# A change to a kernel

A Trainium2 kernel in Tile for eight cores. Each change is traced through the code before it is run; then its result is given, and at the end why.

## The inputs

From the reference program:

~~~python
D_MODEL = 1024
BATCH = 1
SEQ = 512
DEPTH = 2
GRID_W = 64
CTX_LEN = 256
HEAD_DIM = 64
BRANCH_W = 256
N_BRANCH = 4
A_Q_HEADS = 4
A_KV_HEADS = 2
D_Q_HEADS = 4
D_KV_HEADS = 2
FNET_GROUPS = 4
SGU_GROUPS = 4
GROUP_W = 64
CHUNK = 128
Q_BLOCK = 128
WINDOW = 128
ROPE_BASE = 10000.0
EPS = 1e-6
KV_W = 128
IN_SIZES = (BRANCH_W, KV_W, KV_W, BRANCH_W,
            BRANCH_W, KV_W, KV_W, BRANCH_W,
            BRANCH_W, BRANCH_W,
            BRANCH_W, BRANCH_W, BRANCH_W)
IN_W = 9 * BRANCH_W + 4 * KV_W
kernel_name = "hybrid_prefix_dit_block"
_drawn_inputs = setup_float32
def setup_float32(seed: int = 0) -> dict:
    key = jax.random.key(0)
    ks = jax.random.split(key, 24)
    f32 = jnp.float32
    nrm = lambda k, shape, s: jax.random.normal(k, shape, f32) * s
    return {
        'x': nrm(ks[0], (BATCH, SEQ, D_MODEL), 1.0),
        'c': nrm(ks[1], (BATCH, D_MODEL), 1.0),
        'ctx': nrm(ks[2], (BATCH, CTX_LEN, D_MODEL), 1.0),
        'c_ctx': nrm(ks[3], (D_MODEL,), 1.0),
        'norm_w': 1.0 + nrm(ks[4], (DEPTH, D_MODEL), 0.02),
        'w_ada': nrm(ks[5], (DEPTH, D_MODEL, 3 * D_MODEL), 0.5 * D_MODEL ** -0.5),
        'b_ada': nrm(ks[6], (DEPTH, 3 * D_MODEL), 0.02),
        'w_in': nrm(ks[7], (DEPTH, D_MODEL, IN_W), D_MODEL ** -0.5),
        'qn_a': 1.0 + nrm(ks[8], (DEPTH, HEAD_DIM), 0.02),
        'kn_a': 1.0 + nrm(ks[9], (DEPTH, HEAD_DIM), 0.02),
        'qn_d': 1.0 + nrm(ks[10], (DEPTH, HEAD_DIM), 0.02),
        'kn_d': 1.0 + nrm(ks[11], (DEPTH, HEAD_DIM), 0.02),
        'sink_d': nrm(ks[12], (DEPTH, D_Q_HEADS), 0.5),
        'w_fnet': nrm(ks[13], (DEPTH, FNET_GROUPS, GROUP_W, GROUP_W), GROUP_W ** -0.5),
        'w_sp': nrm(ks[14], (DEPTH, SGU_GROUPS, CHUNK, CHUNK), CHUNK ** -0.5),
        'b_sp': 1.0 + nrm(ks[15], (DEPTH, SGU_GROUPS, CHUNK), 0.02),
        'w_br': nrm(ks[16], (DEPTH, N_BRANCH, BRANCH_W, D_MODEL), BRANCH_W ** -0.5),
        'w_merge': nrm(ks[17], (DEPTH, D_MODEL, N_BRANCH * D_MODEL), D_MODEL ** -0.5),
        'b_merge': nrm(ks[18], (DEPTH, N_BRANCH * D_MODEL), 0.02),
        'w_out': nrm(ks[19], (DEPTH, D_MODEL, D_MODEL), D_MODEL ** -0.5),
    }
def setup_float32(seed=0):
    import zlib
    import numpy as np
    out = dict(_drawn_inputs(seed))
    spreads = {}
    factors = {'ctx': 5.779,
     'norm_w': 8.0,
     'b_ada': 3.632,
     'qn_a': 8.0,
     'kn_a': 8.0,
     'qn_d': 8.0,
     'kn_d': 8.0,
     'sink_d': 8.0,
     'b_sp': 8.0,
     'b_merge': 8.0}
    for name, (base, spread) in spreads.items():
        noise = np.random.default_rng([zlib.crc32(name.encode()), seed]).standard_normal(out[name].shape)
        drawn = base * np.exp(spread * noise) if base else spread * noise
        out[name] = jnp.asarray(drawn.astype(out[name].dtype))
    for name, factor in factors.items():
        out[name] = (out[name] * factor).astype(out[name].dtype)
    return out
def setup_inputs():
    return {k: jnp.asarray(v).astype(jnp.bfloat16) for k, v in setup_float32(0).items()}
~~~

## The kernel

This version passes the check below. Parts that the changes do not touch are left out, as marked.

~~~python
import numpy as np
import ml_dtypes
import concourse.bass as bass
from concourse import mybir
from contextlib import ExitStack
BF = mybir.dt.bfloat16
F16 = mybir.dt.float16
F32 = mybir.dt.float32
ACT = mybir.ActivationFunctionType
ALU = mybir.AluOpType
AX = mybir.AxisListType
GROUPS = [list(range(8))]
# ... lines 13 to 22 left out
def _tables():
# ... lines 24 to 31 left out
    tok = np.arange(512)
    inv = 10000.0 ** (-np.arange(16, dtype=np.float64) / 16)
    ar = (tok // 64)[None, :] * inv[:, None]
    ac = (tok % 64)[None, :] * inv[:, None]
# ... lines 36 to 70 left out
def kernel(tc, ins, outs):
    with ExitStack() as es:
        es.enter_context(tc.manual_schedule())
        _body(tc, ins, outs, es)
def _body(tc, ins, outs, es):
    nc = tc.nc
    out = outs[0]
    mm = nc.tensor.matmul
    act = nc.scalar.activation
    V_ = nc.vector
# ... lines 81 to 83 left out
    P = es.enter_context(tc.sbuf_pool(name="persist", bufs=1))
    W = es.enter_context(tc.sbuf_pool(name="work", bufs=1))
# ... lines 86 to 88 left out
    def ld(dst, src, eng=None):
        i = (eng or nc.sync).dma_start(out=dst, in_=src)
        if gate[0] is not None:
            tc.add_manual_dep(i.ins, gate[0].ins.name, SYNC, reason="load behind an exchange")
        return i
    def load(name, shape, dt, src, eng=None):
        t = P.tile(shape, dt, name=name)
        ld(t[:], src, eng)
        return t
    def psbig():
        return big.tile([128, 1024], F32, name="bigt")
    def pssm():
        return smp.tile([128, 512], F32, name="smt")
    def psga():
        return ga.tile([128, 512], F32, name="gat")
    owed = {}
    def bcast(cc, i, o, a, **kw):
        inc = owed.pop(i, 0) + cc.remote_dma_broadcast_einops(o, a, remote_sem=cc.sems[i], **kw)
        return lambda *aps: cc.wait_inc(cc.sems[i], inc, acquire=list(aps))
    def bcast_more(cc, i, o, a, **kw):
        owed[i] = owed.get(i, 0) + cc.remote_dma_broadcast_einops(o, a, remote_sem=cc.sems[i], **kw)
    crow = P.tile([16, 128], BF, name="crow")
    ld(crow[0:8, :], ins["c"][0].rearrange("(k p) -> k p", p=128), nc.scalar)
    ld(crow[8:16, :], ins["c_ctx"][:].rearrange("(k p) -> k p", p=128), nc.gpsimd)
    vecs = P.tile([22, 128], BF, name="vecs")
    ld(vecs[0:6, :], ins["b_ada"][:, :].rearrange("l (j p) -> (l j) p", p=128), nc.scalar)
    ld(vecs[6:22, :], ins["norm_w"][:, :].rearrange("l (j p) -> (l j) p", p=128), nc.scalar)
# ... lines 116 to 118 left out
    def load_wada(l, n):
        t = P.tile([128, 8, 384], BF, name="wada")
        v = ins["w_ada"][l].rearrange("(k p) f -> p k f", p=128)
        s = 8 // n
        for h in range(n):
            ld(t[:, s * h:s * h + s, :], v[:, s * h:s * h + s, :])
        wada[l] = t
    load_wada(0, 2)
    xtm = P.tile([128, 6, 1024], BF, name="xtm")
    for m in range(4):
        ld(xtm[:, m, :], ins["x"][0, 128 * m:128 * m + 128, :], nc.gpsimd if m % 2 else nc.sync)
# ... lines 130 to 134 left out
    def load_win(l, lo, hi):
        if win[l] is None:
            if l == 0:
                win[l] = P.tile([128, 8, 448], BF, name="win0")
            else:
                win[l] = P.tile([128, 6, 1024], BF, name="xtm")[:].rearrange("p m c -> p (m c)")[:, 0:3584].rearrange("p (k f) -> p k f", k=8)
        v = ins["w_in"][l].rearrange("(k p) f -> p k f", p=128)
# ... lines 142 to 153 left out
        for dst, off, n in parts[lo:hi]:
            ld(win[l][:, :, dst:dst + n], v[:, :, bass.ds(off, n)])
    load_win(0, 0, 2)
    eps = P.tile([128, 1], F32, name="eps")
    V_.memset(eps[:], 1e-6)
# ... lines 159 to 164 left out
    blk = P.tile([128, 128], BF, name="blk")
    V_.memset(blk[:], 0.0)
    V_.memset(blk[0:64, 0:64], 1.0 / 64)
    V_.memset(blk[64:128, 64:128], 1.0 / 64)
    eye_h = P.tile([128, 128], F16, name="eye_h")
    modt = [P.tile([128, 24, 2], F32, name=f"mod{l}") for l in range(2)]
# ... lines 171 to 173 left out
    def send_hx(cc, i, h, half):
        s = slice(4 * half, 4 * half + 4)
        bcast(cc, i, Hx[:, s].rearrange("p k (r t) -> p k r t", r=8), h[:, s, :], repeat="R p k t -> S p k R t")(Hx[:, s])
    def send_hc(cc, i, h):
        bcast(cc, i, Hc[:].rearrange("p k (r t) -> p k r t", r=8), h[:], repeat="R p k t -> S p k R t")(Hc[:])
    PARTS = ((64, 0), (32, 1))
    cca = tc.collective(replica_groups=GROUPS, shared_outs=[modt[0][:]], sems=1, stream="a")
    cc = cca.__enter__()
    pc = pssm()
    mm(pc[:, 0:16], lhsT=crow[:], rhs=eye_b[0:16, 0:16], start=True, stop=True)
    th = W.tile([128, 16], F32, name="th")
    V_.tensor_scalar(out=th[:], in0=pc[:, 0:16], scalar1=-1.0, scalar2=80.0, op0=ALU.mult, op1=ALU.min)
    act(out=th[:], in_=th[:], func=ACT.Exp)
    V_.tensor_scalar(out=th[:], in0=th[:], scalar1=1.0, scalar2=None, op0=ALU.add)
# ... lines 188 to 190 left out
    pw = psga()
    for _ in range(8):
        mm(pw[:], lhsT=warm[:, 0:128], rhs=warm[:], start=True, stop=True)
    pv_ = pssm()
# ... lines 195 to 197 left out
    def keep_warm(n):
        pw = psga()
        for _ in range(n):
            mm(pw[:], lhsT=warm[:, 0:128], rhs=warm[:], start=True, stop=True)
    acol = [None, None]
    def mod_own(l):
        pm = psga()
        for k in range(8):
            for j in range(3):
                mm(pm[:, 2 * j:2 * j + 2], lhsT=wada[l][:, k, 128 * j:128 * j + 128], rhs=scT[:, k::8],
                   start=(k == 0 and j == 0), stop=(k == 7), skip_group_check=True)
        mine = W.tile([128, 3, 2], F32, name="modmine")
        i = V_.tensor_add(mine[:], pm[:, 0:6].rearrange("p (j c) -> p j c", c=2), vt[:, 3 * l:3 * l + 3].unsqueeze(2).to_broadcast([128, 3, 2]))
        return mine, i
    def mod_send(cc, i, l, mine):
        bcast(cc, i, modt[l][:].rearrange("p (R j) c -> p R (j c)", R=8), mine[:].rearrange("p j c -> p (j c)"), repeat="R p f -> S p R f")(modt[l][:])
    def mod_send_more(cc, i, l, mine):
        bcast_more(cc, i, modt[l][:].rearrange("p (R j) c -> p R (j c)", R=8), mine[:].rearrange("p j c -> p (j c)"), repeat="R p f -> S p R f")
    def mod_cols(l):
        a = P.tile([128, 8, 2], F32, name=f"acol{l}")
        V_.scalar_tensor_tensor(out=a[:], in0=modt[l][:, 8:16, :], scalar=1.0, in1=vt[:, 6 + 8 * l:14 + 8 * l].unsqueeze(2).to_broadcast([128, 8, 2]),
                                op0=ALU.add, op1=ALU.mult)
        acol[l] = a
    class Norm:
        def __init__(self, T, j):
            self.T, self.j = T, j
            self.sq = W.tile([128, 8, T], BF, name=f"sq{j}")
            self.rs = W.tile([128, T], F32, name=f"rs{j}")
# ... lines 226 to 232 stand in the diff
                self.ps = pssm() if self.j == 0 else psga()
            for k in range(4 * half, 4 * half + 4):
                mm(self.ps[:, 0:self.T], lhsT=ones[:], rhs=self.sq[:, k, :], start=(k == 0), stop=(k == 7))
        def rstd(self):
# ... lines 237 to 275 stand in the diff
    vec2 = P.tile([14, 128], BF, name="vec2")
    ld(vec2[0:8, :], ins["b_merge"][:, :].rearrange("l (j p) -> (l j) p", p=128), nc.gpsimd)
    ld(vec2[8:10, 0:64], ins["qn_a"][:, :], nc.gpsimd)
    ld(vec2[8:10, 64:128], ins["kn_a"][:, :], nc.gpsimd)
    ld(vec2[10:12, 0:64], ins["qn_d"][:, :], nc.gpsimd)
    ld(vec2[10:12, 64:128], ins["kn_d"][:, :], nc.gpsimd)
    ld(vec2[12:14, :], ins["b_sp"][:, bass.ds(grp, 1), :].rearrange("l o p -> (l o) p"))
    keep_warm(8)
    mod_cols(0)
    turn = [0]
    def evac(j, k, src, on_act):
        if on_act:
            act(out=H[j][:, k, :], in_=src, func=ACT.Identity, scale=acol[0][:, k, j:j + 1], bias=modt[0][:, k, j:j + 1])
        else:
            V_.tensor_scalar(out=H[j][:, k, :], in0=src, scalar1=acol[0][:, k, j:j + 1], scalar2=modt[0][:, k, j:j + 1], op0=ALU.mult, op1=ALU.add)
    def turned_x(k):
        ps = (psga, psga, pssm, psbig)[k % 4]()
        for m in range(4):
            mm(ps[:, 128 * m:128 * m + 128], lhsT=xh[:, m, 128 * k:128 * k + 128], rhs=eye_b[:], start=True, stop=True)
        evac(0, k, ps[:, 0:512], k % 2)
    def turned_c(k, p0, p1):
        def at(i):
            return (p0, p1)[i // 2][:, 256 * (i % 2):256 * (i % 2) + 256]
        for i in range(4):
            for m in range(2):
                mm(at(i)[:, 128 * m:128 * m + 128], lhsT=xh[:, 4 + m, 128 * (k + i):128 * (k + i) + 128], rhs=eye_b[:], start=True, stop=True)
        return lambda i, on_act=False: evac(1, k + i, at(i), on_act)
    qT = P.tile([128, 768], F16, name="qT")
    kT = P.tile([128, 768], F16, name="kT")
    nc.gpsimd.memset(qT[64:128, :], 0.0)
    nc.gpsimd.memset(kT[64:128, :], 0.0)
    nc.gpsimd.memset(kT[96:97, :], 64.0)
    wmg = [None, None]
    def load_wmg(l):
        t = P.tile([128, 8, 512], BF, name=f"wmg{l}")
        v = ins["w_merge"][l].rearrange("(k p) f -> p k f", p=128)
        for h in range(4):
            ld(t[:, 2 * h:2 * h + 2, :], v[:, 2 * h:2 * h + 2, :])
        wmg[l] = t
    wbr = [None, None]
    wout = [None, None]
    def load_wbr(l):
        t = P.tile([128, 8, 1024], BF, name="wbr")
        v = ins["w_br"][l].rearrange("b w d -> (b w) d")
        ad = v[0:512, :].rearrange("(R j q) d -> j R q d", R=8, j=4, q=16)
        for j in range(4):
            ld(t[:, j, :], ad[j])
        for b in (2, 3):
            bc = v[256 * b:256 * b + 256, :].rearrange("(R j q) d -> j R q d", R=8, j=2, q=16)
            for j in range(2):
                ld(t[:, 2 * b + j, :], bc[j])
        wbr[l] = t
    def load_wout(l, n=8):
        t = P.tile([128, 8, 1024], BF, name="wout")
        v = ins["w_out"][l].rearrange("(k p) f -> p k f", p=128)
        wout[l] = t
        def part(lo, hi):
            for h in range(lo, hi):
                ld(t[:, h, :], v[:, h, :])
        part(0, n)
        return lambda: part(n, 8)
    ld(qT[64:68, :], tabs["qfar"][bass.ds(pid * 4, 4), :])
    ld(kT[64:68, :], tabs["kfar"][:, :])
    sk8 = P.tile([128, 2, 4], BF, name="sk8")
    ld(sk8[:], ins["sink_d"][:, :].rearrange("(o l) h -> o l h", o=1).to_broadcast([128, 2, 4]))
    xin = P.tile([96, 1024], BF, name="xin")
    load_wmg(0)
    ld(xin[0:64, :], ins["x"][0, bass.ds(pid * 64, 64), :])
    ld(xin[64:96, :], ins["ctx"][0, bass.ds(pid * 32, 32), :])
    load_wada(1, 4)
    wsp = P.tile([128, 2, 128], BF, name="wsp")
    ld(wsp[:], ins["w_sp"][:, bass.ds(grp, 1), :, :].rearrange("l o p q -> p (l o) q"))
    wfn = P.tile([64, 2, 32], BF, name="wfn")
    ld(wfn[:], ins["w_fnet"][:, bass.ds(grp, 1), :, bass.ds((pid % 2) * 32, 32)].rearrange("l o p q -> p (l o) q"))
    dftx = P.tile([128, 2, 4, 512], F16, name="dftx")
    dfv = tabs["dftx"][:, :].rearrange("p (a m n) -> p a m n", a=2, m=4)
    for a in range(2):
        for m in range(2):
            ld(dftx[:, a, 2 * m:2 * m + 2, :], dfv[:, a, 2 * m:2 * m + 2, :])
    dftc = P.tile([128, 2, 2, 256], F16, name="dftc")
    ld(dftc[:], tabs["dftc"][:, :].rearrange("p (a m n) -> p a m n", a=2, m=2))
# ... lines 357 to 362 left out
    wcol, skc, wspT, cw = [], [], [None, None], [None, None]
# ... lines 364 to 370 left out
    g0 = []
    def tables_qk():
        pv2 = psga()
# ... lines 374 to 377 left out
        V_.tensor_scalar(out=wc[:], in0=vt[:, 30:32], scalar1=sel32[:, 1:2], scalar2=sel32[:, 7:8], op0=ALU.mult, op1=ALU.mult)
        V_.tensor_scalar(out=wt_[:], in0=vt[:, 32:34], scalar1=sel32[:, 0:1], scalar2=sel32[:, 7:8], op0=ALU.mult, op1=ALU.mult)
        V_.tensor_add(wc[:], wc[:], wt_[:])
        for l in range(2):
            wcol.append(wc[:, l:l + 1])
    def tables_sink():
        t4 = W.tile([128, 2, 4], F32, name="t4")
        s_ = P.tile([128, 2, 1], F32, name="skc")
        G_.tensor_mul(t4[:], sk8[:], sel32[:, 2:6].unsqueeze(1).to_broadcast([128, 2, 4]))
        G_.tensor_add(t4[:, :, 0:2], t4[:, :, 0:2], t4[:, :, 2:4])
        G_.tensor_add(s_[:], t4[:, :, 0:1], t4[:, :, 1:2])
        G_.tensor_add(s_[:], s_[:], sel32[:, 6:7].unsqueeze(1).to_broadcast([128, 2, 1]))
        for l in range(2):
            skc.append(s_[:, l])
# ... lines 392 to 400 left out
    def proj(dst, w, c0, j, ks=range(8)):
        for k in ks:
            mm(dst, lhsT=w[:, k, c0:c0 + 128], rhs=H[j][:, k, :], start=(k == 0), stop=(k == 7))
    YR = [None, None]
    GR = [None, None]
    class Gates:
        def __init__(self, l, j, cc, sem0):
            self.l, self.j, self.T = l, j, 64 if j == 0 else 32
            self.Gt = W.tile([128, 4, 8, self.T], BF, name=f"Gt{j}")
            self.cc, self.sem0 = cc, sem0
# ... lines 411 to 413 left out
        def _run(self):
            l, j, T = self.l, self.j, self.T
            for c in range(4):
                if j == 0:
                    ps = psga()
                    dst = ps[:]
                else:
                    ps = psga()
# ... lines 422 to 426 left out
                if self.held is None:
                    self.out(c, dst)
                else:
                    self.held.append((c, dst))
                yield
        def out(self, c, dst):
            self.last = act(out=self.Gt[:, c], in_=dst.rearrange("p (s t) -> p s t", s=8), func=ACT.Tanh, scale=0.5, bias=hbm[:, 4 * self.l + c:4 * self.l + c + 1])
            bcast(self.cc, self.sem0 + c, GR[self.j][:, c], self.Gt[:, c], rearrange="R p S f -> S p R f")(GR[self.j][:, c], *self.also.pop(c, ()))
        def release(self):
            for c, dst in self.held:
                self.out(c, dst)
            self.held = None
        def fill(self, n):
            for _ in range(n):
                if next(self.gen, "end") == "end":
                    return
    class Merge:
        def __init__(self, l, j, Z):
            self.l, self.j, self.T, self.Z = l, j, 64 if j == 0 else 32, Z
        def y(self, c, ps, o0):
            l, j, T = self.l, self.j, self.T
            Y = YR[j]
            first = [o0 == 0, o0 == 0]
            def one(b, hh, lhsT, rhs, stop):
                o = 512 * (b % 2) + o0 + T * (2 * (b // 2) + hh)
                mm(ps[:, o:o + T], lhsT=lhsT, rhs=rhs, start=first[b % 2], stop=stop, skip_group_check=True)
                first[b % 2] = False
            for hh in range(2):
                d0 = 512 * hh + 128 * c
                for b in (2, 3):
                    for q in range(2):
                        one(b, hh, wbr[l][:, 2 * b + q, d0:d0 + 128], Y[:, 2 * b + q, :], q == 1)
            for hh in range(2):
                d0 = 512 * hh + 128 * c
                for q in range(4):
                    for b in range(2):
                        one(b, hh, wbr[l][64 * b:64 * b + 64, q, d0:d0 + 128], Y[64 * b:64 * b + 64, q, :], q == 3)
        def gate1(self, c):
            V_.tensor_scalar(out=GR[self.j][:, c], in0=GR[self.j][:, c], scalar1=1.0, scalar2=None, op0=ALU.add)
        def gatemul(self, c, ps, o0, through=False, split=False):
# ... lines 467 to 469 left out
            if split:
                ye = W.tile([128, 2, 2 * T], F16, name="yes")
                act(out=ye[:].rearrange("p s f -> p (s f)"), in_=ps[:, o0:o0 + 4 * T], func=ACT.Copy)
                V_.tensor_mul(pr[:, 1], g[:, 1], ps[:, 512 + o0:512 + o0 + 4 * T].rearrange("p (s f) -> p s f", s=2))
                V_.tensor_mul(pr[:, 0], g[:, 0], ye[:])
            elif through:
                ye = W.tile([128, 2, 2, 2 * T], F16, name=f"ye{c % 2}")
                act(out=ye[:].rearrange("p b s f -> p b (s f)"), in_=ps[:].rearrange("p (b f) -> p b f", b=2)[:, :, o0:o0 + 4 * T], func=ACT.Copy)
# ... lines 478 to 483 left out
        def pair(self, c, ps):
            T = 32
# ... lines 486 to 498 left out
    class Layer:
        def __init__(self, l):
            self.l, self.w, self.so = l, win[l], 0
            self.sq = W.tile([128, 768], BF, name="qsq")
# ... lines 503 to 507 left out
            self.mx = W.tile([128, 6], F32, name="mx")
            self.m16 = W.tile([128, 6], F16, name="m16")
            self.es = W.tile([128, 6], F32, name="es")
            self.den = W.tile([128, 6], F32, name="den")
            self.on = W.tile([128, 6, 64], F16, name="on")
            self.oc = W.tile([128, 6, 32], BF, name="oc")
            self.Gs = W.tile([128, 768], BF, name="Gs")
        def square(self, a, b):
            act(out=self.sq[:, a:b], in_=self.qk[:, a:b], func=ACT.Square)
        def sums(self, a, b):
            mm(self.ss[:, a + self.so:b + self.so], lhsT=blk[:], rhs=self.sq[:, a:b], start=True, stop=True)
        def rstd(self, a, b):
            act(out=self.rq[:, a:b], in_=self.ss[:, a + self.so:b + self.so], func=ACT.Ln, bias=eps[:])
            act(out=self.rq[:, a:b], in_=self.rq[:, a:b], func=ACT.Exp, scale=-0.5)
        def normed(self, a, b):
            V_.scalar_tensor_tensor(out=self.qn[:, a:b], in0=self.qk[:, a:b], scalar=wcol[self.l], in1=self.rq[:, a:b], op0=ALU.mult, op1=ALU.mult)
        def rot(self, pr):
            self.pr = pr
            mm(pr[:, 0:512], lhsT=ctab[:, T_ROT:T_ROT + 128], rhs=self.qn[:, 0:512], start=True, stop=True)
        def rope(self):
# ... lines 528 to 531 left out
            V_.tensor_add(kT[0:64, 0:512], t1[64:128, :], t2[64:128, :])
            V_.tensor_add(qT[0:64, 0:512], t1[0:64, :], t2[0:64, :])
        def ctx_norm(self, dst, p0, src):
            p = slice(p0, p0 + 64)
            V_.scalar_tensor_tensor(out=dst[0:64, 512:768], in0=src[p, :], scalar=wcol[self.l][p, :], in1=self.rq[p, 512:768], op0=ALU.mult, op1=ALU.mult)
        def tok(self, g, c0=0, c1=192, between=None, ps=None):
            ps = pssm() if ps is None else ps
            n = c1 - c0
            for m2 in range(2):
                if m2 == 1 and between is not None:
                    between()
                for k in range(8):
                    mm(ps[:, 192 * m2:192 * m2 + n], lhsT=htile(2 * g + m2, k), rhs=self.w[:, k, 256 + c0:256 + c1], start=(k == 0), stop=(k == 7))
            act(out=RAW[:, 2 * g:2 * g + 2, c0:c1], in_=ps[:, 0:384].rearrange("p (m c) -> p m c", m=2)[:, :, 0:n], func=ACT.Copy)
# ... lines 546 to 550 left out
        def silu_a(self, ps, a, b):
            act(out=self.zt[:, a:b], in_=ps, func=ACT.Tanh, scale=0.5)
        def silu_v(self, ps, a, b):
            V_.scalar_tensor_tensor(out=self.zs[:, a:b], in0=self.zt[:, a:b], scalar=1.0, in1=ps, op0=ALU.add, op1=ALU.mult)
        def smax(self, i):
            ps = psbig()
            lo = 0
            q = qT[:, 128 * i:128 * i + 128]
            if i < 4:
                mm(ps[:, 0:512], lhsT=q, rhs=kT[:, 0:512], start=True, stop=False)
                if i > 0:
                    mm(ps[:, 128 * (i - 1):128 * i], lhsT=eye_h[:], rhs=mask[:, 0:128], start=False, stop=(i == 3))
                if i < 3:
                    mm(ps[:, 128 * (i + 1):128 * (i + 2)], lhsT=eye_h[:], rhs=mask[:, 128:256], start=False, stop=True)
            else:
                lo = 512
            mm(ps[:, 512:768], lhsT=q, rhs=kT[:, 512:768], start=True, stop=True)
            V_.reduce_max(self.mx[:, i:i + 1], ps[:, lo:768], axis=AX.X)
        def smax_x(self, i):
            ps = psbig()
            q = qT[:, 128 * i:128 * i + 128]
            mm(ps[:, 0:512], lhsT=q, rhs=kT[:, 0:512], start=True, stop=False)
            if i > 0:
                mm(ps[:, 128 * (i - 1):128 * i], lhsT=eye_h[:], rhs=mask[:, 0:128], start=False, stop=(i == 3))
# ... lines 575 to 588 stand in the diff
            for i in range(lo, hi):
                o = 128 * (i - base)
                mm(pm[96:97, o:o + 128], lhsT=self.m16[:, i:i + 1], rhs=eye_h[:], start=True, stop=True, tile_position=(0, 96))
        def maxrow(self, pm, lo, hi, base, on_act=False):
            (nc.scalar.copy if on_act else V_.tensor_copy)(qT[96:97, 128 * lo:128 * hi], pm[96:97, 128 * (lo - base):128 * (hi - base)])
        def sinkexp(self, lo, hi):
            return act(out=self.es[:, lo:hi], in_=self.m16[:, lo:hi], func=ACT.Exp, scale=64.0, bias=skc[self.l])
        def dft(self, j, G=None):
            G = psbig() if G is None else G
            T, n, m0, d = (512, 4, 0, dftx) if j == 0 else (256, 2, 4, dftc)
            for m in range(n):
                for a in range(2):
                    mm(G[64 * a:64 * a + 64, 0:T], lhsT=RAW[:, m0 + m, 0:64], rhs=d[:, a, m, :], start=(m == 0), stop=(m == n - 1))
            return G
        def dft_out(self, G, j):
            a, b = ((0, 512), (512, 768))[j]
            act(out=self.Gs[:, a:b], in_=G[:, 0:b - a], func=ACT.Copy)
        def st(self, j):
            ps = pssm()
            mm(ps[:], lhsT=kT[:, 128 * j:128 * j + 128], rhs=qT[:, 0:512], start=True, stop=(j >= 4))
            if j < 4:
                if j > 0:
                    mm(ps[:, 128 * (j - 1):128 * j], lhsT=eye_h[:], rhs=mask[:, 0:128], start=False, stop=(j == 3))
                if j < 3:
                    mm(ps[:, 128 * (j + 1):128 * (j + 2)], lhsT=eye_h[:], rhs=mask[:, 128:256], start=False, stop=True)
            act(out=self.PT[:, j, :], in_=ps[:], func=ACT.Exp)
        def pv(self, first, j, last):
            for i in range(4):
                mm(self.acc[:, 65 * i:65 * i + 65], lhsT=self.PT[:, j, 128 * i:128 * i + 128], rhs=RAW[:, j, 128:193], start=(first and i == 0), stop=last, skip_group_check=True)
        def weigh(self, acc, lo, hi):
            n = hi - lo
            a = acc[:, 0:65 * n].rearrange("p (i c) -> p i c", c=65)
            V_.tensor_add(self.den[:, lo:hi].unsqueeze(2), a[:, :, 64:65], self.es[:, lo:hi].unsqueeze(2))
            V_.reciprocal(self.den[:, lo:hi], self.den[:, lo:hi])
            V_.tensor_mul(self.on[:, lo:hi, :], a[:, :, 0:64], self.den[:, lo:hi].unsqueeze(2).to_broadcast([128, n, 64]))
        def sgu(self, ps, lo, hi):
            n = 32 * (hi - lo)
            mm(ps[:, 0:n].rearrange("p (m c) -> p m c", c=32), lhsT=wspT[self.l], rhs=self.UV[:, lo:hi, 0:32], start=True, stop=True)
            self.sgu_v(ps, lo, hi)
        def sgu_v(self, ps, lo, hi):
            n = 32 * (hi - lo)
            V_.scalar_tensor_tensor(out=self.oc[:, lo:hi, :], in0=ps[:, 0:n].rearrange("p (m c) -> p m c", c=32), scalar=vt[:, 34 + self.l:35 + self.l],
                                    in1=self.UV[:, lo:hi, 32:64], op0=ALU.add, op1=ALU.mult)
        def out_mix(self, O, lo, hi):
            n = 128 * (hi - lo)
            mm(O[64:96, 0:n], lhsT=cw[self.l], rhs=self.Gs[:, 128 * lo:128 * hi], start=True, stop=True, tile_position=(0, 64))
            for i in range(lo, hi):
                o = 128 * (i - lo)
                mm(O[96:128, o:o + 128], lhsT=self.oc[:, i, :], rhs=eye_b[:], start=True, stop=True, tile_position=(0, 96))
        def out_att(self, O, lo, hi):
            for i in range(lo, hi):
                o = 128 * (i - lo)
                mm(O[0:64, o:o + 128], lhsT=self.on[:, i, :], rhs=eye_b[:], start=True, stop=True)
        def y(self, O, Y, j):
            a, b = ((0, 512), (512, 768))[j]
            return V_.tensor_mul(Y[:], O[:, 0:b - a].rearrange("p (s t) -> p s t", s=8), self.zs[:, a:b].rearrange("p (s t) -> p s t", s=8))
    def send_y(cc, i, Y, j):
        bcast(cc, i, YR[j][:], Y[:], rearrange="R (j q) S t -> S (R q) j t", sizes={"q": 16})(YR[j][:])
    def weigh_x(L, gx, fills, G, hooks={}):
        L.PT = W.tile([128, 6, 512], BF, name="PT")
        order = (4, 5, 0, 1, 2, 3)
        for n, j in enumerate(order):
            L.st(j)
            if n == 1:
                L.dft_out(G, 0)
                O = psbig()
                L.acc = O[:, 512:1024]
# ... lines 656 to 659 left out
            gx.fill(fills[n])
            if n == 4:
                L.out_mix(O, 0, 4)
            if n in hooks:
                hooks[n]()
        gx.fill(fills[6])
        L.pv(False, 3, True)
        L.weigh(L.acc, 0, 4)
        gx.fill(fills[7])
        L.out_att(O, 0, 4)
        Yx = W.tile([128, 8, 64], BF, name="Yx")
        return Yx, L.y(O, Yx, 0)
    for j, T in ((0, 64), (1, 32)):
        YR[j] = P.tile([128, 8, T], BF, name=f"YR{j}")
        GR[j] = P.tile([128, 4, 8, T], BF, name=f"GR{j}")
    ccb = tc.collective(replica_groups=GROUPS, shared_outs=[YR[0][:], GR[0][:], modt[1][:]], sems=5, stream="b")
    cc = ccb.__enter__()
    L = Layer(0)
    gx = Gates(0, 0, cc, 1)
    L.qk = psbig()
    z = pssm()
    for k in range(4):
        turned_x(k)
# ... lines 683 to 733 stand in the diff
    mine, _ = mod_own(1)
    mod_send_more(cc, 1, 1, mine)
    gx.also[0] = (modt[1][:],)
    L.smax(0)
    L.tok(2, ps=psga(), between=lambda: L.smax(1))
    L.gelu(0, 6)
    L.silu_a(z[:], 0, 512)
    nc.scalar.preload_act_table_set("exp_and_others")
    tables_mix(0, psga())
    L.smax(2)
    L.maxcol(0, 3)
    gx.fill(3)
    L.smax(3)
    gx.fill(2)
    pm = pssm()
    L.maxmove(pm, 0, 3, 0)
    L.maxrow(pm, 0, 3, 0, True)
    L.maxcol(3, 4)
    gx.fill(2)
    pm3 = psga()
    L.maxmove(pm3, 3, 4, 3)
    L.maxrow(pm3, 3, 4, 3)
# ... lines 756 to 761 left out
    Yx, yi = weigh_x(L, gx, (1, 1, 2, 2, 2, 2, 2, 4), G)
    send_y(cc, 0, Yx, 0)
    gx.fill(99)
    gate[0] = gx.last
# ... lines 766 to 772 left out
    gc = Gates(0, 1, cc, 2)
    gc.held = []
    def ctx_scores():
        ps = pssm()
        for j in (4, 5):
            mm(ps[:, 256 * (j - 4):256 * (j - 4) + 256], lhsT=kT[:, 128 * j:128 * j + 128], rhs=qT[:, 512:768], start=True, stop=True)
        act(out=PC[:], in_=ps[:], func=ACT.Exp)
    def ctx_values():
        acc = CT[:, 0:130]
        for j in (4, 5):
            for i in range(2):
                mm(acc[:, 65 * i:65 * i + 65], lhsT=PC[:, 256 * (j - 4) + 128 * i:256 * (j - 4) + 128 * i + 128], rhs=RAW[:, j, 128:193], start=(j == 4 and i == 0), stop=(j == 5), skip_group_check=True)
    def ctx_y():
        O = pssm()
# ... lines 787 to 789 left out
        send_y(cc, 6, Yc, 1)
    class MergeX:
        def __init__(self, l, Z):
            self.m, self.prs, self.ps = Merge(l, 0, Z), [], [None] * 4
        def y(self, c):
            self.ps[c] = psbig()
            self.m.y(c, self.ps[c], 0)
# ... lines 797 to 803 left out
    xT = [P.tile([128, 8, T], F32, name=f"xT{j}") for T, j in PARTS]
    def x_turned():
        px = psga()
        T, j = PARTS[0]
        for k in range(8):
            mm(px[:, T * k:T * k + T], lhsT=xin[0:64, 128 * k:128 * k + 128], rhs=eye_b[0:64, 0:64], start=True, stop=True)
        act(out=xT[0][:], in_=px[:].rearrange("p (k t) -> p k t", t=64), func=ACT.Copy)
    def c_turned():
        px = psga()
        for k in range(8):
            mm(px[:, 32 * k:32 * k + 32], lhsT=xin[64:96, 128 * k:128 * k + 128], rhs=eye_b[64:96, 64:96], start=True, stop=True)
        act(out=xT[1][:], in_=px[:, 0:256].rearrange("p (k t) -> p k t", t=32), func=ACT.Copy)
    L.smax(4)
    L.smax(5)
    L.maxcol(4, 6)
# ... lines 819 to 822 left out
    pm = pssm()
    L.maxmove(pm, 4, 6, 4)
    L.maxrow(pm, 4, 6, 4)
# ... lines 826 to 830 left out
    zc = pssm()
    proj(zc[:, 0:256], L.w, 128, 1)
# ... lines 833 to 837 left out
    CT = psga()
    L.dft(1, CT[:, 256:512])
    mg.mul(3)
    mod_cols(1)
    def out_x(Z, wo, po, cs):
        T = Z.shape[-1]
        for c in cs:
            if c < 3:
                for hh in range(2):
                    for d in range(8):
                        mm(po[d // 4][:, T * (d % 4):T * (d % 4) + T], lhsT=wo[:, 4 * hh + c, 128 * d:128 * d + 128], rhs=Z[:, c, hh, :], start=(c == 0 and hh == 0 and (d == 0 or d == 4 and T == 64)), stop=False, skip_group_check=True)
            else:
                for d in range(8):
                    for hh in range(2):
                        mm(po[d // 4][:, T * (d % 4):T * (d % 4) + T], lhsT=wo[:, 4 * hh + 3, 128 * d:128 * d + 128], rhs=Z[:, 3, hh, :], start=False, stop=(hh == 1), skip_group_check=True)
    pt = psbig()
    po = (pt[:, 0:512], pt[:, 512:1024])
    out_x(Zx, wout[0], po, (0,))
    ctx_values()
    L.dft_out(CT[:, 256:512], 1)
    out_x(Zx, wout[0], po, (1,))
    mm(CT[:, 192:256].rearrange("p (m c) -> p m c", c=32), lhsT=wspT[0], rhs=L.UV[:, 4:6, 0:32], start=True, stop=True)
    gc.fill(2)
    out_x(Zx, wout[0], po, (2,))
    gc.fill(2)
# ... lines 863 to 871 stand in the diff
            V_.tensor_add(x1[j][:, s[h], :], x1[j][:, s[h], :], xT[j][:, s[h], :])
            nn.square(x1[j], h)
            nn.scale(x1[j], 1, h)
    nx, nctx = Norm(64, 0), Norm(32, 1)
    update(nx, po)
    L.silu_v(zc[:, 0:256], 512, 768)
    L.weigh(CT, 4, 6)
    L.sgu_v(CT[:, 192:256], 4, 6)
    nx.sums(0)
    gc.fill(2)
    nx.sums(1)
    gc.fill(2)
    ccb.__exit__(None, None, None)
    ccx = tc.collective(replica_groups=GROUPS, shared_outs=[Hx[:], GR[1][:], YR[1][:]], sems=7, stream="c")
    cc = ccx.__enter__()
    gc.cc = cc
    O = pssm()
    L.out_mix(O, 4, 6)
    L.out_att(O, 4, 6)
    gc.fill(8)
    nx.rstd()
    nx.times(0)
    nx.shift(1, 0)
    send_hx(cc, 0, nx.h, 0)
    nx.times(1)
    nx.shift(1, 1)
    send_hx(cc, 1, nx.h, 1)
    L.y(O, Yc, 1)
    send_y(cc, 6, Yc, 1)
    gc.release()
    c_turned()
    gc.fill(99)
    tables_mix(1, pssm())
    Zc = W.tile([128, 4, 2, 32], BF, name="Zc")
    mgc = Merge(0, 1, Zc)
    G_.memset(qT[96:97, 0:512], 0.0)
    nc.scalar.preload_act_table_set("natural_log_exp_and_others")
    ccx.__exit__(None, None, None)
    FO = P.tile([128, 8, 512], BF, name="FO")
    ccf = tc.collective(replica_groups=GROUPS, shared_outs=[Hc[:], YR[0][:], GR[0][:], FO[:]], sems=8, stream="f")
    cc = ccf.__enter__()
    L = Layer(1)
    gx = Gates(1, 0, cc, 1)
    qs = psbig()
    L.qk, L.ss = qs, qs[:, 512:1024]
    z = pssm()
# ... lines 918 to 926 stand in the diff
    L.square(0, 512)
    L.sums(0, 512)
# ... lines 929 to 951 stand in the diff
    gate[0] = None
    nc.scalar.preload_act_table_set("gelu_and_others")
    L.gelu(0, 4)
    L.silu_a(z[:], 0, 512)
    nc.scalar.preload_act_table_set("natural_log_exp_and_others")
    gx.held = []
    gx.fill(2)
    for i in range(4):
# ... lines 960 to 983 stand in the diff
    send_y(cc, 5, Yx, 0)
    gx.fill(99)
    pt = (psga(), psga())
    gcol = W.tile([128, 8], F32, name="gcol")
    ghi = W.tile([128, 8], BF, name="ghi")
    glo = W.tile([128, 8], BF, name="glo")
    V_.tensor_scalar(out=gcol[:], in0=modt[1][:, 16:24, 0], scalar1=0.25, scalar2=None, op0=ALU.mult)
    V_.tensor_copy(ghi[:], gcol[:])
    V_.tensor_sub(glo[:], gcol[:], ghi[:])
    for k in range(8):
        h, c = k // 4, k % 4
        mm(pt[0][64 * h:64 * h + 64, 128 * c:128 * c + 128], lhsT=x1[0][:, k, :], rhs=eye_f[:], start=True, stop=True)
        for n, gg in enumerate((ghi, glo)):
            mm(pt[1][64 * h:64 * h + 64, 128 * c:128 * c + 128], lhsT=gg[:, k:k + 1].to_broadcast([128, 64]), rhs=eye_b[:], start=(n == 0), stop=(n == 1))
    xtok = P.tile([128, 512], F32, name="xtok")
    act(out=xtok[:], in_=pt[0][:], func=ACT.Copy)
    gtok = P.tile([128, 512], F32, name="gtok")
    act(out=gtok[:], in_=pt[1][:], func=ACT.Copy)
    Zx = W.tile([128, 4, 2, 64], BF, name="Zx")
    po = psga()
    fo = W.tile([128, 512], F32, name="fo")
    fb = [W.tile([128, 256], BF, name=f"fb{n}") for n in range(2)]
    def out_tok(c):
        for n in range(2):
            for hh in range(2):
                for h in range(2):
                    mm(po[64 * h:64 * h + 64, 256 * n:256 * n + 256], lhsT=Zx[:, c, hh, :], rhs=wout[1][:, 4 * hh + c, 512 * h + 256 * n:512 * h + 256 * n + 256],
                       start=(c == 0 and hh == 0 and n == 0), stop=(c == 3 and hh == 1), skip_group_check=True)
            if c == 3:
                s = slice(256 * n, 256 * n + 256)
                V_.tensor_mul(fo[:, s], po[:, s], gtok[:, s])
                V_.tensor_add(fb[n][:], fo[:, s], xtok[:, s])
                bcast(cc, 6 + n, FO[:, :, s], fb[n][:], repeat="R p f -> S p R f")(FO[:, :, s])
# ... lines 1017 to 1029 left out
~~~

## The check

Each version is built for the chip and then run in the instruction-level simulator with its race detector on. The run must end, and the outputs must be finite and agree with the reference within bounds. A version can fail by a data race, a semaphore race, a deadlock, NaN or inf, wrong values, a read of memory that it has not written, or a refusal by the build. The simulator fills memory that was never written with NaN and refuses most reads of bytes that still belong to an earlier tile. Tile gives a tile its slot at its first write; tiles of one tag take their slots in the order in which the code first writes them, while other ready work may be reordered; a deadlock over slots is found when the kernel is built.

## Change 1, to the kernel above

~~~diff
--- before.py
+++ after.py
@@ -226,7 +226,7 @@
             self.xa = W.tile([128, 8, T], F32, name=f"xa{j}")
             self.h = W.tile([128, 8, T], F16, name=f"hown{j}")
         def square(self, x, half):
-            s = slice(4 * half, 4 * half + 4)
+            s = slice(0, 8) if half is None else slice(4 * half, 4 * half + 4)
             act(out=self.sq[:, s, :], in_=x[:, s, :], func=ACT.Square)
         def sums(self, half):
             if half == 0:
@@ -237,39 +237,53 @@
             act(out=self.rs[:], in_=self.ps[:, 0:self.T], func=ACT.Ln, bias=eps[:])
             act(out=self.rs[:], in_=self.rs[:], func=ACT.Exp, scale=-0.5)
         def scale(self, x, l, half):
-            s = slice(4 * half, 4 * half + 4)
-            nc.gpsimd.tensor_mul(self.xa[:, s, :], x[:, s, :], acol[l][:, s, self.j:self.j + 1].to_broadcast([128, 4, self.T]))
+            s = slice(0, 8) if half is None else slice(4 * half, 4 * half + 4)
+            nc.gpsimd.tensor_mul(self.xa[:, s, :], x[:, s, :], acol[l][:, s, self.j:self.j + 1].to_broadcast([128, s.stop - s.start, self.T]))
         def times(self, half, x=None):
-            s = slice(4 * half, 4 * half + 4)
-            V_.tensor_mul(self.xa[:, s, :], (self.xa if x is None else x)[:, s, :], self.rs[:].unsqueeze(1).to_broadcast([128, 4, self.T]))
+            s = slice(0, 8) if half is None else slice(4 * half, 4 * half + 4)
+            V_.tensor_mul(self.xa[:, s, :], (self.xa if x is None else x)[:, s, :], self.rs[:].unsqueeze(1).to_broadcast([128, s.stop - s.start, self.T]))
         def shift(self, l, half):
-            s = slice(4 * half, 4 * half + 4)
-            return V_.tensor_add(self.h[:, s, :], self.xa[:, s, :], modt[l][:, s, self.j:self.j + 1].to_broadcast([128, 4, self.T]))
+            s = slice(0, 8) if half is None else slice(4 * half, 4 * half + 4)
+            return V_.tensor_add(self.h[:, s, :], self.xa[:, s, :], modt[l][:, s, self.j:self.j + 1].to_broadcast([128, s.stop - s.start, self.T]))
     ssq = P.tile([128, 6], F32, name="ssq")
     xh = P.tile([128, 6, 1024], F16, name="xh")
     junk_a = W.tile([128, 1024], BF, name="junk_a")
     junk_v = W.tile([128, 1024], BF, name="junk_v")
-    def scale_tok(m):
-        V_.tensor_scalar(out=xh[:, m, :], in0=xtm[:, m, :], scalar1=ssq[:, m:m + 1], scalar2=None, op0=ALU.mult)
-    act(out=junk_a[:], in_=xtm[:, 0, :], func=ACT.Square, accum_out=ssq[:, 0:1])
+    POS = {1: 0, 3: 1, 0: 2, 2: 3, 4: 4, 5: 5}
+    def col(m):
+        return ssq[:, POS[m]:POS[m] + 1]
+    def scale_tok(m, on_act=False):
+        if on_act:
+            act(out=xh[:, m, :], in_=xtm[:, m, :], func=ACT.Copy, scale=col(m))
+        else:
+            V_.tensor_scalar(out=xh[:, m, :], in0=xtm[:, m, :], scalar1=col(m), scalar2=None, op0=ALU.mult)
+    def sumsq_v(m, lo=0, acc=None):
+        V_.scalar_tensor_tensor(out=junk_v[:, lo:], in0=xtm[:, m, lo:], scalar=1.0, in1=xtm[:, m, lo:], op0=ALU.mult, op1=ALU.mult, accum_out=col(m) if acc is None else acc)
+    def sumsq_a(m, hi=1024, acc=None):
+        act(out=junk_a[:, 0:hi], in_=xtm[:, m, 0:hi], func=ACT.Square, accum_out=col(m) if acc is None else acc)
+    def rstd_tok(lo, hi):
+        act(out=ssq[:, lo:hi], in_=ssq[:, lo:hi], func=ACT.Ln, scale=1.0 / 1024, bias=eps[:])
+        act(out=ssq[:, lo:hi], in_=ssq[:, lo:hi], func=ACT.Exp, scale=-0.5)
+    sumsq_a(1)
     mine, mi = mod_own(0)
     mod_send(cc, 0, 0, mine)
-    def sumsq_v(m):
-        V_.scalar_tensor_tensor(out=junk_v[:], in0=xtm[:, m, :], scalar=1.0, in1=xtm[:, m, :], op0=ALU.mult, op1=ALU.mult, accum_out=ssq[:, m:m + 1])
-    def rstd_tok(lo):
-        act(out=ssq[:, lo:lo + 2], in_=ssq[:, lo:lo + 2], func=ACT.Ln, scale=1.0 / 1024, bias=eps[:])
-        act(out=ssq[:, lo:lo + 2], in_=ssq[:, lo:lo + 2], func=ACT.Exp, scale=-0.5)
-    sumsq_v(1)
-    act(out=junk_a[:], in_=xtm[:, 2, :], func=ACT.Square, accum_out=ssq[:, 2:3])
-    rstd_tok(0)
-    sumsq_v(3)
-    rstd_tok(2)
-    for m in range(4):
-        scale_tok(m)
+    sumsq_a(3)
+    rstd_tok(0, 2)
+    sumsq_v(0)
+    part = P.tile([128, 2], F32, name="part")
+    sumsq_a(2, 512, part[:, 0:1])
+    sumsq_v(2, 512, part[:, 1:2])
+    V_.tensor_add(col(2), part[:, 0:1], part[:, 1:2])
+    rstd_tok(2, 4)
+    scale_tok(1)
+    scale_tok(3)
+    scale_tok(0, True)
+    scale_tok(2)
+    sumsq_a(4)
     cca.__exit__(None, None, None)
     gate[0] = mi
+    ld(xtm[:, 4, :], ins["ctx"][0, 0:128, :], nc.gpsimd)
     load_win(0, 2, 5)
-    ld(xtm[:, 4, :], ins["ctx"][0, 0:128, :], nc.gpsimd)
     ld(xtm[:, 5, :], ins["ctx"][0, 128:256, :], nc.gpsimd)
     ctab = load("ctab", [128, T_W], F16, tabs["tab"][bass.ds(pid * 128, 128), :])
     load_win(0, 5, 9)
@@ -575,14 +589,16 @@
             if i < 3:
                 mm(ps[:, 128 * (i + 1):128 * (i + 2)], lhsT=eye_h[:], rhs=mask[:, 128:256], start=False, stop=True)
             V_.reduce_max(self.mx[:, i:i + 1], ps[:, 0:512], axis=AX.X)
-        def smax_c(self):
-            mc = W.tile([128, 4], F32, name="mxc")
-            for g in range(2):
-                ps = psbig()
-                for i in range(2):
-                    mm(ps[:, 256 * i:256 * i + 256], lhsT=qT[:, 256 * g + 128 * i:256 * g + 128 * i + 128], rhs=kT[:, 512:768], start=True, stop=True)
-                V_.reduce_max(mc[:, 2 * g:2 * g + 2].unsqueeze(2), ps[:, 0:512].rearrange("p (i c) -> p i c", i=2), axis=AX.X)
-                V_.tensor_tensor(out=self.mx[:, 2 * g:2 * g + 2], in0=self.mx[:, 2 * g:2 * g + 2], in1=mc[:, 2 * g:2 * g + 2], op=ALU.max)
+        def maxcol_x(self):
+            self.mxs = W.tile([128, 4], F32, name="mxs")
+            V_.tensor_scalar(out=self.mxs[:], in0=self.mx[:, 0:4], scalar1=skc[self.l], scalar2=-1.0 / 64, op0=ALU.max, op1=ALU.mult)
+        def smax_c(self, g):
+            mc = W.tile([128, 2], F32, name=f"mxc{g}")
+            ps = psbig()
+            for i in range(2):
+                mm(ps[:, 256 * i:256 * i + 256], lhsT=qT[:, 256 * g + 128 * i:256 * g + 128 * i + 128], rhs=kT[:, 512:768], start=True, stop=True)
+            V_.reduce_max(mc[:].unsqueeze(2), ps[:, 0:512].rearrange("p (i c) -> p i c", i=2), axis=AX.X)
+            V_.scalar_tensor_tensor(out=self.m16[:, 2 * g:2 * g + 2], in0=mc[:], scalar=-1.0 / 64, in1=self.mxs[:, 2 * g:2 * g + 2], op0=ALU.mult, op1=ALU.min)
         def maxcol(self, lo, hi):
             V_.tensor_scalar(out=self.m16[:, lo:hi], in0=self.mx[:, lo:hi], scalar1=skc[self.l], scalar2=-1.0 / 64, op0=ALU.max, op1=ALU.mult)
         def maxmove(self, pm, lo, hi, base):
@@ -683,51 +699,46 @@
     for k in range(8):
         proj(L.qk[:, 0:512], L.w, 0, 0, (k,))
         proj(z[:], L.w, 128, 0, (k,))
-        if k == 0:
-            sumsq_v(5)
-        if k == 1:
-            act(out=junk_a[:], in_=xtm[:, 4, :], func=ACT.Square, accum_out=ssq[:, 4:5])
         if k < 4:
             turned_x(k + 4)
-        if k == 1:
-            rstd_tok(4)
+    sumsq_v(5)
+    L.square(0, 512)
+    rstd_tok(4, 6)
     scale_tok(4)
     scale_tok(5)
-    L.square(0, 512)
-    pt = psbig()
-    e = turned_c(0, pt[:, 0:512], pt[:, 512:1024])
-    e(0)
-    e(1)
     L.ss = psga()
-    L.sums(0, 512)
-    L.rstd(0, 512)
+    def mid():
+        L.sums(0, 512)
+        L.rstd(0, 512)
+    L.tok(0, between=mid)
     tables_qk()
     tables_sink()
     for T, j in PARTS:
         g = P.tile([128, 8, T], F32, name=f"g0{j}")
         G_.tensor_scalar(out=g[:], in0=modt[0][:, 16:24, j:j + 1].to_broadcast([128, 8, T]), scalar1=0.25, scalar2=None, op0=ALU.mult)
         g0.append(g)
-    def proj_c(*ks):
-        proj(L.qk[:, 512:768], L.w, 0, 1, ks)
+    pt = psbig()
+    e = turned_c(0, pt[:, 0:512], pt[:, 512:1024])
+    L.normed(0, 512)
     e(2, True)
     e(3, True)
-    L.normed(0, 512)
-    L.tok(0)
-    e = turned_c(4, psga(), psga())
     e(0)
     e(1)
+    e = turned_c(4, psga(), pssm())
     e(2, True)
     e(3, True)
-    L.rot(psbig())
+    e(0)
+    e(1)
+    L.rot(psga())
     L.rope()
-    proj_c(0, 1, 2, 3, 4, 5, 6, 7)
-    L.square(512, 768)
+    def proj_c():
+        proj(L.qk[:, 512:768], L.w, 0, 1)
+        L.square(512, 768)
+    L.tok(1, between=proj_c)
     L.ss, L.so = L.qk, 256
+    L.sums(512, 768)
+    L.rstd(512, 768)
     V_.tensor_scalar(out=hbm[:], in0=vt[:, 22:30], scalar1=0.5, scalar2=None, op0=ALU.mult)
-    def mid():
-        L.sums(512, 768)
-        L.rstd(512, 768)
-    L.tok(1, between=mid)
     nc.scalar.preload_act_table_set("gelu_and_others")
     L.ctx_norm(kT, 64, L.qk[:, 512:768])
     L.ctx_norm(qT, 0, L.qk[:, 512:768])
@@ -863,9 +874,15 @@
     out_x(Zx, wout[0], po, (3,))
     nc.scalar.preload_act_table_set("natural_log_exp_and_others")
     x1 = [P.tile([128, 8, T], F32, name=f"x1{j}") for T, j in PARTS]
-    def update(nn, po):
+    def update(nn, po, pt=None):
         T, j = nn.T, nn.j
         s = [slice(4 * h, 4 * h + 4) for h in range(2)]
+        if pt is not None:
+            V_.tensor_mul(x1[j][:], pt[:, 0:8 * T].rearrange("p (c t) -> p c t", t=T), g0[j][:])
+            V_.tensor_add(x1[j][:], x1[j][:], xT[j][:])
+            nn.square(x1[j], None)
+            nn.scale(x1[j], 1, None)
+            return
         for h in range(2):
             V_.tensor_mul(x1[j][:, s[h], :], po[h][:, 0:4 * T].rearrange("p (c t) -> p c t", t=T), g0[j][:, s[h], :])
         for h in range(2):
@@ -918,9 +935,9 @@
     proj(L.qk[:, 0:512], L.w, 0, 0, range(4))
     proj(z[:], L.w, 128, 0, range(4))
     yc = psbig()
-    for c in range(4):
+    for c in (0, 2):
         mgc.y(c, yc, 128 * c)
-    for c in (0, 2):
+        mgc.y(c + 1, yc, 128 * c + 128)
         mgc.pair(c, yc)
     proj(L.qk[:, 0:512], L.w, 0, 0, range(4, 8))
     proj(z[:], L.w, 128, 0, range(4, 7))
@@ -929,23 +946,22 @@
     proj(z[:], L.w, 128, 0, (7,))
     L.rstd(0, 512)
     L.normed(0, 512)
-    L.tok(0)
     pt = psga()
     po = (pt[:, 0:128], pt[:, 128:256])
-    out_x(Zc, wout[0], po, range(4))
+    L.tok(0, between=lambda: out_x(Zc, wout[0], po, range(4)))
     L.rot(psga())
-    update(nctx, po)
+    update(nctx, po, pt)
     def mid():
         nctx.sums(0)
         nctx.sums(1)
         nctx.rstd()
-    L.tok(1, between=mid)
+        nctx.times(None)
+        return nctx.shift(1, None)
+    last = []
+    L.tok(1, between=lambda: last.append(mid()))
+    last = last[0]
+    send_hc(cc, 0, nctx.h)
     L.rope()
-    for half in range(2):
-        nctx.times(half)
-    for half in range(2):
-        last = nctx.shift(1, half)
-    send_hc(cc, 0, nctx.h)
     gate[0] = last
     load_wbr(1)
     load_wout(1)
@@ -960,24 +976,29 @@
         L.smax_x(i)
         gx.fill(1)
     L.silu_v(z[:], 0, 512)
+    L.maxcol_x()
     kp = psbig()
     for k in range(8):
         mm(kp[:, 0:256], lhsT=L.w[:, k, 0:128], rhs=Hc[:, k, :], start=(k == 0), stop=(k == 7))
     act(out=L.sq[:, 512:768], in_=kp[:, 0:256], func=ACT.Square)
     gx.fill(2)
-    L.tok(2, 128, 192, between=lambda: mm(kp[:, 512:768], lhsT=blk[:], rhs=L.sq[:, 512:768], start=True, stop=True))
+    mm(kp[:, 512:768], lhsT=blk[:], rhs=L.sq[:, 512:768], start=True, stop=True)
     act(out=L.rq[:, 512:768], in_=kp[:, 512:768], func=ACT.Ln, bias=eps[:])
     act(out=L.rq[:, 512:768], in_=L.rq[:, 512:768], func=ACT.Exp, scale=-0.5)
+    L.tok(2, 128, 192)
     nc.scalar.preload_act_table_set("exp_and_others")
     L.ctx_norm(kT, 64, kp[:, 0:256])
+    gx.fill(3)
+    gx.release()
+    L.smax_c(0)
+    L.smax_c(1)
     gx.fill(4)
-    gx.release()
-    L.smax_c()
-    L.maxcol(0, 4)
-    gx.fill(5)
-    pm = pssm()
-    L.maxmove(pm, 0, 4, 0)
-    L.maxrow(pm, 0, 4, 0)
+    for g in range(2):
+        pm = pssm()
+        L.maxmove(pm, 2 * g, 2 * g + 2, 2 * g)
+        L.maxrow(pm, 2 * g, 2 * g + 2, 2 * g, g == 0)
+        if g == 0:
+            gx.fill(1)
     L.sinkexp(0, 4)
     G = L.dft(0)
     Yx, yi = weigh_x(L, gx, (1, 1, 2, 2, 2, 2, 2, 4), G)
~~~

### Trace

1. Hunks in order, no judgement.
 - `Norm.square/scale/times/shift`: `half=None` now means slice(0, 8); broadcasts use `s.stop - s.start`.
 - Token norm: `POS`/`col` permute `ssq` columns; new `part` [128,2]; `scale_tok` may run on ACT; `sumsq_a(4)` appears before `cca.__exit__`; `ld(xtm[:, 4, :], ...)` moves ahead of `load_win(0, 2, 5)`.
 - `smax_c(g)` split, new `mxs` and `mxc0/mxc1`, `m16` written directly.
 - Layer 0 start: order of ctx transposes, `tok(0)`, `tok(1)`, rot; PSUM tags big, smp, ga reassigned.
 - `update` gets `pt`, a single pass.
 - `mgc.y`/`pair` interleaved.
 - Layer 1: `out_x(Zc)` inside `tok(0)`, ctx norm inside `tok(1)`.
 - Layer 1 scores: `maxcol_x`, fills moved, two `pm` tiles.

2. The `Norm` helpers. For half 0, s = 0:4 and the broadcast is [128,4,T]; for half 1, 4:8, again 4; for None, 0:8 and [128,8,T]. `xa`, `sq` and `h` are all [128,8,T], so shapes agree. `xa` is written by `scale` before `times` reads it. Nothing is left open there.

3. `ssq` columns. POS gives m=1→0, 3→1, 0→2, 2→3, 4→4, 5→5. `rstd_tok(0, 2)` therefore covers tokens 1 and 3, whose sums come from `sumsq_a(1)` and `sumsq_a(3)`. `rstd_tok(2, 4)` covers 0 and 2. Token 0 is summed by `sumsq_v(0)`. Token 2 is summed as columns 0:512 into `part[:, 0:1]` and 512:1024 into `part[:, 1:2]`, then added into `col(2)` = `ssq[:, 3:4]`. All four are complete before their Ln. Each `scale_tok` uses the same `col(m)`. The permutation is consistent.

4. ACT operands. `scale_tok(0, True)` is ACT Copy with a [128,1] scale in SBUF; the Trainium skill's ScalarE page allows the scale as a per-partition pointer operand. `junk_v[:, lo:]` with lo=512 has the 512 columns of the matching input. The operands are legal.

5. Who writes `xtm[:, 4, :]` before `sumsq_a(4)`? The tile is `xtm = P.tile([128, 6, 1024], ...)`, filled by `for m in range(4): ld(xtm[:, m, :], ...)`: m = 0, 1, 2, 3. Slices 4 and 5 come from `ins["ctx"]`. The new order is:
 - `scale_tok(2)`
 - `sumsq_a(4)`, which is `act(out=junk_a[:, 0:1024], in_=xtm[:, 4, 0:1024], func=ACT.Square, accum_out=ssq[:, 4:5])`
 - `cca.__exit__(None, None, None)`
 - `gate[0] = mi`
 - `ld(xtm[:, 4, :], ins["ctx"][0, 0:128, :], nc.gpsimd)`

 The read stands ahead of the load in the code. The load did move up, past `load_win(0, 2, 5)`, but not past the square.

6. Could dependency tracking put the load first? Dependencies are recorded as the instructions are traced. At the square, the recorded writers of `xtm` are the four x loads into slices 0 to 3; the ctx load does not exist yet. When it is traced, it becomes a write after a read, so it waits for the square. The order is thus fixed the wrong way round, not left loose, so no race is reported for this pair.

7. Could an earlier printed line fill slice 4? `load_win` for l=1 reuses the tag `xtm`, but that is layer 1 and later. Lines 130 to 134 are left out; the printed ctx load for 0:128 is the one the passing code uses, and its `sumsq` of slice 4 came inside the k loop, after that load. On the printed lines no writer comes earlier. The old position, at `k == 1`, is deleted and no second `sumsq_a(4)` follows.

8. Consequence. `xtm` is persistent with one buffer, first written near the start, and its slices 4 and 5 hold never-written bytes. Those are NaN in the simulator. The ACTIVATE reads all 1024 of them per partition and would accumulate NaN into `ssq[:, 4:5]`. Further on, `rstd_tok(4, 6)`, `scale_tok(4)` and `turned_c` would carry it into `H[1]`. The bad access itself is the read of unwritten memory, and it comes first.

9. Remaining places: layer 0 PSUM. `L.ss = psga()` is first written by `sums` inside `tok(0)`, after its pssm tile. `turned_c(4, psga(), pssm())` has i=0,1 in the ga tile and i=2,3 in the sm tile; `e(2, True)`, `e(3, True)`, `e(0)`, `e(1)` read both out before `tok(1)` needs its pssm. `z` stays held throughout. `proj_c` needs all eight `H[1]` slices, all evacuated by then. No slot cycle is visible, though the buffer counts are in lines left out.

10. `L.ss, L.so = L.qk, 256`: `sums(512, 768)` writes columns 768:1024 of `qk`, in the bank of `qk[:, 512:768]`. The Trainium skill's PSUM page says a starting matmul clears the bank's bits and not its data. The projection into 512:768 is finished by then, inside `proj_c`, so its values survive for `ctx_norm`.

11. `smax_c`: `mxs` = max(mx, sink)·(−1/64), and `m16` = min(mc·(−1/64), mxs) = −max(all)/64, the value `maxcol` gave. g=0 fills columns 0:2 and g=1 fills 2:4. `maxcol_x` precedes both and follows the four `smax_x`. Values match.

12. `mgc`: y(0), y(1), pair(0), y(2), y(3), pair(2). `first` is true only for c=0, as o0 = 128·c, so later columns still find their bits clear in the shared banks. `update(nctx, po, pt)`: `pt[:, 0:256]` viewed as 8 by 32 is exactly both halves of `po`. `mid` runs sums, rstd, times and shift in order before `send_hc`, and `last` is filled by the lambda. These close.

13. Two `pm` tiles: maxmove for g covers tiles 2g and 2g+1, base 2g, so offsets are 0 and 128; row copies are 256 wide. Sound.

14. Weighing: one fault, certain on every schedule, because the tracked order itself places the square before the load. The forecast is that the run stops or is flagged at `sumsq_a(4)` reading `xtm[:, 4, :]` before it is written; a report as NaN is the alternative label for the same fault.

Verdict before the run: it reads memory that it has not written, or goes out of bounds (chance of passing: 4 in 100).

### Result

The version read memory that it had not written, or went out of bounds.

~~~text
concourse.bass_interp.WorkerFailure: Worker process crashed during simulation: 1 (exit code 1), 2 (exit code 1), 3 (exit code 1), 4 (exit code 1), 5 (exit code 1), 6 (exit code 1), 7 (exit code 1), 8 (exit code 1)
Worker 1 raised RuntimeError: Attempt to read data for sbuf tensor xtm_123 (id: 10) accessed memory that's uninitialized
(The other workers' errors are in this exception's `raised`, and on stderr.)
~~~

## Trying a fix

Steps 5 to 8 found this fault: `xtm_123` in the message is the tile `xtm`, whose slice 4 `sumsq_a(4)` reads before its only printed load. The square has to follow `ld(xtm[:, 4, :], ...)`; directly behind it keeps the early start. `sumsq_v(5)` already follows its load.

~~~diff
--- before.py
+++ after.py
@@ -280,8 +280,8 @@
     scale_tok(0, True)
     scale_tok(2)
-    sumsq_a(4)
     cca.__exit__(None, None, None)
     gate[0] = mi
     ld(xtm[:, 4, :], ins["ctx"][0, 0:128, :], nc.gpsimd)
+    sumsq_a(4)
     load_win(0, 2, 5)
     ld(xtm[:, 5, :], ins["ctx"][0, 128:256, :], nc.gpsimd)
~~~

The square is now traced after the load, so it waits for the written bytes, and `rstd_tok(4, 6)` still follows it. The load depends on `mi`, an earlier vector instruction, and on nothing written after the Square, so ScalarE waiting here closes no cycle. No tile is added. The remaining risk is a fault hidden behind the first one, in the reordered PSUM tiles or the layer 1 fills, whose left-out buffer counts cannot be checked; the printed order shows none. Chance of passing: 85 in 100.

The patched version passed the check.

The run confirms that the patched version passes the check; it was not run on a chip. The patch cures the fault, since `sumsq_a(4)` now depends on the load of slice 4. It gives up only the Square's place before `cca.__exit__`, where no data was available, and keeps the rest of the change. The removed line and the added line are one move of one instruction, and the printed code shows no other place to mend.

## Why change 1 failed

A read depends only on writes traced before it: dependencies are recorded as the instructions are traced, so a load traced later can only be held behind the read. Before the change, the Square of slice 4 stood in the k loop, after the load, and that protected it.

A chip would not be safe either: `ssq[:, 4:5]` would come from whatever lay there before, and `scale_tok(4)` would in general scale the first 128 context rows wrongly. Not run on a chip.

The trace in hindsight. The forecast was right. Step 5 decided it, by listing the writers of `xtm` against the traced position of the Square, and steps 6 to 8 carried it to the unwritten read. Step 7 rested partly on left-out lines 130 to 134; the result settles that no load of slice 4 stood there. Step 9 left the buffer counts of the PSUM tags open. They are not printed, but the patched version keeps that tag order and passes, so no slot deadlock occurs there. Steps 10 to 13 named no second fault, and the patched version carries those same edits through the check.

To carry over. When a change hoists a computation on one slice of a tile, list the writes of that slice, loads included, in code order: a write traced after the read cannot feed it, even if the write was moved up as well.
